# A change to a kernel

A Trainium2 kernel in raw Bass. Each change is traced through the code before it is run; then its result is given, and at the end why.

## The inputs

From the reference program:

~~~python
D_MODEL = 1024
BATCH = 1
SEQ = 256
DEPTH = 1
N_META = 16
BLOCK = 128
PAD_FRONT = BLOCK - N_META
HEAD_DIM = 64
FOX_HEADS = 8
SWA_Q_HEADS = 8
SWA_KV_HEADS = 2
WINDOW = 128
N_BUCKETS = 32
MAX_DISTANCE = 128
D_FF = 2816
EPS = 1e-6
NEG = -1e30
FORGET_BIAS_INIT = 2.0
FOX_W = FOX_HEADS * HEAD_DIM
SWA_QW = SWA_Q_HEADS * HEAD_DIM
SWA_KVW = SWA_KV_HEADS * HEAD_DIM
D_IN = 3 * FOX_W + FOX_HEADS + SWA_QW + 2 * SWA_KVW + 2 * D_MODEL
DEPTH_2 = 2
N_MIXERS = 2
N_A = (DEPTH_2 + 1) // 2
N_B = DEPTH_2 // 2
CHUNK = 128
A_WIDTH = D_MODEL
A_GROUPS = 8
A_GROUP_DIM = A_WIDTH // A_GROUPS
N_HEADS = 8
HEAD_DIM_2 = D_MODEL // N_HEADS // 2
V_HEAD_DIM = 2 * HEAD_DIM_2
QK_WIDTH = N_HEADS * 2 * HEAD_DIM_2
V_WIDTH = N_HEADS * V_HEAD_DIM
Q_BLOCK = 128
ROT_DIM = HEAD_DIM_2 // 4
ROPE_THETA = 500000.0
D_FF_2 = 4 * D_MODEL
PLE_DIM = 256
MAX_POS_OFFSET = 4096
RMS_EPS = 1e-6
LN_EPS = 1e-5
SUBLN_EPS = 1e-5
_drawn_inputs = setup_inputs
def setup_inputs(seed=0):
    out = dict(first_inputs(seed))
    for name, value in second_inputs(seed + 1).items():
        if name != "x":
            out[name + "_2"] = value
    return out
def setup_inputs(seed=0):
    import zlib
    import numpy as np
    out = dict(_drawn_inputs(seed))
    spreads = {}
    factors = {'forget_bias': 28.88,
     'fox_q_norm': 3.124,
     'fox_k_norm': 3.106,
     'swa_q_norm': 5.824,
     'swa_k_norm': 6.53,
     'swa_sinks': 8.0,
     'g_ple_pre_2': 4.957,
     'a_ln_g_2': 3.549,
     'a_ln_b_2': 7.77,
     'b_lam_q1_2': 8.0,
     'b_lam_k1_2': 4.471,
     'b_lam_q2_2': 8.0,
     'b_subln_g_2': 2.701,
     'ple_b_gate_2': 25.636}
    for name, (base, spread) in spreads.items():
        noise = np.random.default_rng([zlib.crc32(name.encode()), seed]).standard_normal(out[name].shape)
        drawn = base * np.exp(spread * noise) if base else spread * noise
        out[name] = __import__('jax').numpy.asarray(drawn.astype(out[name].dtype))
    for name, factor in factors.items():
        out[name] = (out[name] * factor).astype(out[name].dtype)
    return out
~~~

## The kernel

This version passes the check below. Parts that the changes do not touch are left out, as marked.

~~~python
import math
from collections import deque
from contextlib import ExitStack
import numpy as np
import concourse.bass as bass
from concourse import mybir
F32 = mybir.dt.float32
F32R = mybir.dt.float32r
I32 = mybir.dt.int32
ALU = mybir.AluOpType
ACT = mybir.ActivationFunctionType
X = mybir.AxisListType.X
P = 128
D = 1024
SEQ = 256
N_META = 16
D_FF = 2816
D_FF_2 = 4096
HEADS = 8
HD = 64
SWA_KV = 2
WINDOW = 128
N_BUCKETS = 32
MAX_DISTANCE = 128
PLE_DIM = 256
ROT = 16
# ... lines 27 to 31 left out
META = 2
TILES = (0, 1)
ALL_TILES = (0, 1, META)
ROWS = (P, P, N_META)
FIRST_TOKEN = (0, P, SEQ)
KEYS = N_META + SEQ
FOX_D = HD + 2
KC = D // P
COLS = 512
PIECE_K = 2
RAW_SLOTS = 4
SPLIT_SLOTS = 6
FOX_W = HEADS * HD
KV_W = SWA_KV * HD
# ... lines 46 to 54 left out
def bias_selector():
# ... lines 56 to 59 left out
    half = N_BUCKETS // 2
# ... lines 61 to 69 left out
class Queue:
    def __init__(self, sem):
        self.sem, self.count, self.steps, self.reached = sem, 0, [], {}
    def wait(self, *marks):
        for sem, value in marks:
            if self.reached.get(sem.name, 0) < value:
                self.reached[sem.name] = value
                self.steps.append(lambda e, sem=sem, value=value: e.wait_ge(sem, value))
    def run(self, make, *marks):
        self.wait(*marks)
        self.count += 1
        self.steps.append(lambda e: make(e).then_inc(self.sem, 1))
        return (self.sem, self.count)
# ... lines 83 to 85 left out
    def dma(self, out, in_, sem, n, *marks, **kw):
        self.wait(*marks)
        self.steps.append(lambda e: e.dma_start(out, in_, **kw).then_inc(sem, 16))
# ... lines 89 to 92 left out
class Slots:
    def __init__(self, buffers):
        self.free = deque((b, ()) for b in buffers)
    def take(self):
        return self.free.popleft()
    def give(self, buffer, *marks):
        self.free.append((buffer, marks))
class Block:
# ... lines 101 to 104 left out
    def source(self, j):
# ... lines 106 to 109 left out
        self.hi, self.lo, self.ready, self.free, self.scale = hi, lo, {}, {}, {}
    def forget(self, t):
        for key in [key for key in self.ready if key[0] == t]:
# ... lines 113 to 154 left out
def two_blocks(nc, w, out):
    stages, stream = plan(w)
    hold = ExitStack()
    def sb(name, shape, dt=F32, where=hold):
# ... lines 159 to 161 left out
    pe, act, dve, pool, sp = (Queue(sem(n)) for n in ("pe_done", "act_done", "dve_done", "pool_done", "sp_done"))
# ... lines 163 to 174 left out
    temps = Slots([sb(f"temp{i}", [P, HEADS * FOX_D]) for i in range(4)])
# ... lines 176 to 183 left out
    minus_half = sb("minus_half", [P, 16])
# ... lines 185 to 190 left out
    banks = Slots([hold.enter_context(nc.psum_tensor(f"bank{i}", [P, 512], F32)) for i in range(8)])
    h = [h_main[:, 0, :], h_main[:, 1, :], h_meta[:, :]]
    row = [row_main[:, 0, :], row_main[:, 1, :], row_meta[:, :]]
    h_ready = {}
    row_free = {t: () for t in ALL_TILES}
    used = [0]
    def stat(n=1):
        used[0] += n
        assert used[0] <= 1024
        return stats[:, used[0] - n:used[0]]
# ... lines 201 to 207 left out
    def act_fn(o, i, f, *marks, **kw):
        return act.run(lambda e: e.activation(o, i, f, **kw), *marks)
    def tt(o, a, b, op, *marks, q=dve):
        return q.run(lambda e: e.tensor_tensor(o, a, b, op), *marks)
    def ts(o, a, s1, s2, op0, op1, *marks, q=dve):
        return q.run(lambda e: e.tensor_scalar(o, a, s1, s2, op0, op1) if op1 is not None
                     else e.tensor_scalar(o, a, s1, None, op0), *marks)
    def stt(o, a, s, b, op0, op1, *marks):
        return dve.run(lambda e: e.scalar_tensor_tensor(out=o, in0=a, scalar=s, in1=b, op0=op0, op1=op1), *marks)
    def reduce(o, a, op, *marks):
        return dve.run(lambda e: e.tensor_reduce(o, a, X, op), *marks)
    def rsqrt_mean(o, total, n, eps, *marks):
        m = stat(total.shape[1])[0:total.shape[0], :]
        a = ts(m, total, 1.0 / n, eps, ALU.mult, ALU.add, *marks, q=pool)
        return tt(o, m, minus_half[0:total.shape[0], 0:total.shape[1]], ALU.pow, a, half_set, q=pool)
    later = deque()
    def defer(fn, units=3):
        later.append([units, fn])
# ... lines 226 to 246 left out
    def load_next():
        n = len(loads)
        b, j = stream[n]
        marks = splits[n - RAW_SLOTS] if n >= RAW_SLOTS else ()
        loads.append(sp.dma(raw[:, n % RAW_SLOTS, :, 0:b.n], b.source(j), raw_sems[n % RAW_SLOTS],
                            n // RAW_SLOTS + 1, *marks))
    def split_next():
        n = len(splits)
        b, j = stream[n]
        source = raw[:, n % RAW_SLOTS, :, 0:b.n]
        hi, lo = w_hi[:, n % SPLIT_SLOTS, :, 0:b.n], w_lo[:, n % SPLIT_SLOTS, :, 0:b.n]
        former = (released[n - SPLIT_SLOTS],) if n >= SPLIT_SLOTS else ()
        a = act_fn(hi, source, ACT.Copy, loads[n], *former)
        v = tt(lo, source, hi.bitcast(F32), ALU.subtract, a)
        splits.append((a, v))
        if len(loads) < len(stream):
            load_next()
    def advance():
        while len(splits) < min(len(released) + SPLIT_SLOTS, len(stream)):
            split_next()
# ... lines 267 to 276 left out
    gain_sems = [sem(f"gain{i}_loaded") for i in range(3)]
    gain_marks = []
    def load_gain(*marks):
        n = len(gain_marks)
        if n < len(gain_order):
            gain_marks.append(sp.dma(gains_sb[:, n % 3, :], gain_order[n].broadcast_to([P, D]), gain_sems[n % 3], n // 3 + 1, *marks))
    class Gain:
        def __init__(self, n, uses):
            self.n, self.left, self.marks = n, uses, []
        def ap(self, rows, c0=0, n=D):
            return gains_sb[0:rows, self.n % 3, c0:c0 + n]
        def mark(self):
            return gain_marks[self.n]
        def done(self, mark):
            self.marks.append(mark)
            self.left -= 1
            if not self.left:
                load_gain(*self.marks)
    small_sems = [0]
    def small(q, o, i, *marks, **kw):
        small_sems[0] += 1
        return q.dma(o, i, sem(f"small{small_sems[0]}"), 1, *marks, **kw)
    h_ready[0] = small(sp, h_main[:, 0, :], w["x"][0, 0:P, :])
    load_gain()
    h_ready[1] = small(sp, h_main[:, 1, :], w["x"][0, P:SEQ, :])
    h_ready[META] = small(sp, h_meta[:, :], w["meta_tokens"])
    for _ in range(RAW_SLOTS):
# ... lines 304 to 306 left out
    m_id = pool.run(lambda e: e.memset(ident[:, :], 0.0))
    half_set = pool.run(lambda e: e.memset(minus_half[:, :], -0.5))
    def select(o, i, base, cm, pattern, cmp, fill, *marks):
        return pool.run(lambda e: e.affine_select(out=o, in_=i, compare_op=cmp, fill=fill, base=base,
                                                  pattern=pattern, channel_multiplier=cm), *marks)
    ident_set = select(ident[:, :], ident[:, :], 0, 1, [[-1, P]], ALU.not_equal, 1.0, m_id)
    a = pool.run(lambda e: e.memset(flip[:, :], 0.0))
    flip_set = select(flip[:, :], flip[:, :], -(P - 1), 1, [[1, P]], ALU.not_equal, 1.0, a)
    a = pool.run(lambda e: e.memset(causal[:, :], 0.0))
    causal_set = select(causal[:, :], causal[:, :], 0, 1, [[-1, P]], ALU.is_ge, NEG, a)
    a = pool.run(lambda e: e.memset(upto[:, :], 1.0))
    upto_set = select(upto[:, 0:P], upto[:, 0:P], 0, -1, [[1, P]], ALU.is_ge, 0.0, a)
    m_fa = small(pool, fa_raw[:, :, :], w["w_in"][0][:, C_FA:C_FA + HEADS].rearrange("(c p) n -> p c n", p=P))
    m_fb = small(pool, forget_b[:, :], w["forget_bias"].broadcast_to([P, HEADS]))
# ... lines 321 to 327 stand in the diff
        n, c0 = ROWS[t], FIRST_TOKEN[t]
        last = None
        for c in range(0, chunks, 4):
            k = min(4, chunks - c)
            bank, free = banks.take()
            for i in range(k):
                last = turn(bank[:, i * n:(i + 1) * n], source[0:n, (c + i) * P:(c + i + 1) * P], *marks, *free, ident_set)
            got = bank[:, 0:k * n].rearrange("p (c n) -> p c n", n=n)
            hi = to.hi[:, first_chunk + c:first_chunk + c + k, c0:c0 + n]
            lo = to.lo[:, first_chunk + c:first_chunk + c + k, c0:c0 + n]
            a = act_fn(hi, got, ACT.Copy, last, *to.free.get(t, ()))
            v = tt(lo, got, hi.bitcast(F32), ALU.subtract, a)
            banks.give(bank, v)
            for i in range(k):
                to.ready[t, first_chunk + c + i] = (a, v)
        return last
    def products(blocks, x, epilogue, lead=SPLIT_SLOTS, tail=SPLIT_SLOTS):
        pieces = [(b, j) for b in blocks for j in range(b.pieces)]
        held = {}
        def go(b, j, t):
# ... lines 348 to 350 left out
            if (b, t) not in held:
                held[b, t], free = banks.take()
# ... lines 353 to 356 left out
            for i in range(PIECE_K):
                k = k0 + j * PIECE_K + i
                if (t, k) not in operand.ready:
                    flush()
                while (t, k) not in operand.ready:
# ... lines 362 to 365 left out
                mm_quiet(o, xh, wh, j == 0 and i == 0, False, *operand.ready[t, k], *splits[b.at + j])
# ... lines 367 to 388 left out
    def products_by_feature(blocks, epilogue):
        for b in blocks:
            held = []
            for f in range(b.n // P):
                bank, free = banks.take()
                held.append((bank, free))
            for j in range(b.pieces):
                slot = (b.at + j) % SPLIT_SLOTS
                for f, (bank, free) in enumerate(held):
                    if j == 0:
                        pe.wait(*free)
                    for i in range(PIECE_K):
# ... lines 401 to 403 left out
                        pe.wait(*splits[b.at + j], *[m for t in ALL_TILES for m in x_t.ready[t, k]])
# ... lines 405 to 411 left out
                        tick()
                release(mark)
                for t in ALL_TILES:
                    x_t.free[t] = (mark,)
    def square_sum(source, *marks):
        n, width = source.shape
        ss = stat()[0:n, :]
        a = act_fn(junk[0:n, 0:width], source, ACT.Square, *marks, *last_square, accum_out=ss)
# ... lines 420 to 429 stand in the diff
        x_t.forget(t)
# ... lines 431 to 437 stand in the diff
        x_t.scale[t] = (r, rsqrt_of_halves(r, sums, EPS))
        def turn_it():
            for half in range(2):
                last = turn_split(row[t][:, halves[half]], t, 4, x_t, 4 * half, marks[half])
            row_free[t] = (last,)
        defer(turn_it, units)
    def pre_norm_whole(t, gain, units=0):
        n = ROWS[t]
        r = stat()[0:n, :]
        x_t.forget(t)
        sums = [square_sum(h[t][0:n, s], h_ready[t][i]) for i, s in enumerate(halves)]
        p = rsqrt_of_halves(r, sums, EPS)
        marks = [stt(row[t][0:n, s], h[t][0:n, s], r, gain.ap(n, i * COLS, COLS), ALU.mult, ALU.mult, p,
                     gain.mark(), *row_free[t]) for i, s in enumerate(halves)]
        gain.done(marks[1])
        def turn_it():
            for half in range(2):
                last = turn_split(row[t][:, halves[half]], t, 4, x_t, 4 * half, marks[half])
            row_free[t] = (last,)
        defer(turn_it, units)
    parts = {}
    def post_norm_part(t, half, source, mark, bank, gain, then):
        ss, a = square_sum(source, mark)
        tmp, free = temps.take()
        v = tt(tmp[:, 0:COLS], source, gain.ap(P, half * COLS, COLS), ALU.mult, a, gain.mark(), *free)
        if bank is not None:
            banks.give(bank, v)
        parts.setdefault(t, []).append((half, tmp, v, (ss, a)))
        if len(parts[t]) < 2:
            return
# ... lines 468 to 480 stand in the diff
                      sb(f"{name}_hid_lo", [P, D_FF // P, KEYS], F32R, region))
        fresh = region_marks()
        held = {}
        def hidden(b, t, bank, mark):
            n = ROWS[t]
            if b.name[0] == "gate":
                buf, free = temps.take()
                r, scaled = x_t.scale.get(t, (1.0, mark))
                a = act_fn(buf[0:n, 0:b.n], bank[0:n, 0:b.n], ACT.Silu, mark, scaled, *free, scale=r)
                held[t] = (buf, a)
                banks.give(bank, a)
                return
            buf, a = held.pop(t)
            r, scaled = x_t.scale.get(t, (1.0, mark))
            v = stt(buf[0:n, 0:b.n], bank[0:n, 0:b.n], r, buf[0:n, 0:b.n], ALU.mult, ALU.mult, mark, a, scaled)
            banks.give(bank, v)
            def turn_it():
                act.wait(*fresh)
                dve.wait(*fresh)
                temps.give(buf, turn_split(buf, t, b.n // P, hid, b.name[1] * (COLS // P), v))
            defer(turn_it, 4)
        products(stages[name + "_in"], lambda b: (x_t, 0), hidden)
        add_half(name, hid, then)
    def add_half(name, hid, then):
        def residual(b, t, bank, mark):
            n, c = ROWS[t], b.c0
            to = h[t][0:n, c:c + b.n]
            v = stt(to, bank[0:n, 0:b.n], 0.5, to, ALU.mult, ALU.add, mark)
            banks.give(bank, v)
            if b.name[1] == 0:
                h_ready[t] = (v,)
            else:
                h_ready[t] += (v,)
                then(t)
        products(stages[name + "_out"], lambda b: (hid, 0), residual)
    def region_marks():
        return [(q.sem, q.count) for q in (pe, act, dve, pool) if q.count]
    pre = Gain(0, 3)
    for t in ALL_TILES:
# ... lines 520 to 526 stand in the diff
    sel_sb, table_sb = selector[:, 0:U_ALL], selector[:, U_ALL:U_ALL + HEADS]
    a = pool.run(lambda e: e.memset(table_sb, 1.0))
    m_table = small(pool, table_sb[0:N_BUCKETS, :], w["rel_bias_table"], a)
    m_sel = small(pool, sel_sb, w["bias_selector"])
    bias_dram = nc.dram_tensor("bias_rows", [HEADS, U_ALL], F32, kind="Internal").ap()
    bias_marks = []
    def bias_rows():
        for c in range(0, U_ALL, 512):
            n = min(512, U_ALL - c)
            bank, free = banks.take()
            a = mm(bank[0:HEADS, 0:n], table_sb, sel_sb[:, c:c + n], True, True, m_table, m_sel, *free)
            tmp, free = temps.take()
            v = dve.run(lambda e, o=tmp[0:HEADS, 0:n], s=bank[0:HEADS, 0:n]: e.tensor_copy(o, s), a, *free)
            banks.give(bank, v)
            bias_marks.append(small(sp, bias_dram[:, c:c + n], tmp[0:HEADS, 0:n], v))
            temps.give(tmp, bias_marks[-1])
# ... lines 543 to 545 left out
    def hidden_by_feature(b, f, bank, mark):
        kind, i = b.name
        k = i * (COLS // P) + f
        hi, lo = hid.hi[:, k, :], hid.lo[:, k, :]
        got, kept = bank[:, 0:KEYS], silu[:, f, :]
        if kind == "gate":
            silu_ready[f] = act_fn(kept, got, ACT.Silu, mark, *silu_free.get(f, ()))
            banks.give(bank, silu_ready[f])
            return
        v = tt(kept, got, kept, ALU.mult, mark, silu_ready[f])
        banks.give(bank, v)
        a = act_fn(hi, kept, ACT.Copy, v)
        v = tt(lo, kept, hi.bitcast(F32), ALU.subtract, a)
        silu_free[f] = (v,)
        for t in ALL_TILES:
            hid.ready[t, k] = (a, v)
    silu_ready, silu_free = {}, {}
    defer(bias_rows, 16)
# ... lines 564 to 566 left out
    region = ExitStack()
    def rsb(name, shape, dt=F32):
        return sb(name, shape, dt, region)
    fresh = region_marks()
    va, va_m = rsb("va", [P, 2, FOX_W]), rsb("va_meta", [N_META, FOX_W])
    vb, vb_m = rsb("vb", [P, 2, KV_W]), rsb("vb_meta", [N_META, KV_W])
    gates = rsb("gates", [P, 2, 2 * D])
    qa_t, qb_t = rsb("qa_t", [FOX_D, HEADS, SEQ]), rsb("qb_t", [P, 4, SEQ])
    ka_t, kb_t = rsb("ka_t", [FOX_D, HEADS, KEYS]), rsb("kb_t", [P, SWA_KV, KEYS])
# ... lines 576 to 582 stand in the diff
        return bass.AP(bias_dram.tensor, u0, [[1, P], [U_ALL, HEADS], [1, width]])
    bias_loaded = [small(pool, window_b[:, :, :], diagonals(0, 2 * P), *fresh, *bias_marks),
                   small(pool, meta_b[:, 0, :, :], diagonals(U_WINDOW, N_META)),
                   small(pool, meta_b[:, 1, :, :], diagonals(U_WINDOW + U_META, N_META))]
    act.wait(*fresh)
# ... lines 588 to 597 stand in the diff
        v = reduce(ss, sq[0:n, 0:width].rearrange("p (h d) -> p h d", d=HD), ALU.add, a)
        p = rsqrt_mean(r, ss, HD, EPS, v)
        p = ts(r, r, rx, None, ALU.mult, None, p, q=pool)
        buf = sq
        by_head = buf[0:n, 0:heads * stride].rearrange("p (h d) -> p h d", d=stride)[:, :, 0:HD]
        v = tt(by_head, source.rearrange("p (h d) -> p h d", d=HD),
               r.unsqueeze(2).broadcast_to([n, heads, HD]), ALU.mult, p)
        g = head_gains[0:n, gain_i, :].unsqueeze(1).broadcast_to([n, heads, HD])
        if not twice:
            v = tt(by_head, by_head, g, ALU.mult, v, m_hg[gain_i])
        else:
            for c in range(2):
                v2 = tt(buf[0:n, 2 * width:4 * width].rearrange("p (h c d) -> p h c d", c=2, d=HD)[:, :, c, :],
                        by_head, g, ALU.mult, v, m_hg[gain_i])
            v = v2
        return buf, v
    def store_turned(t, buf, c0, chunks, to, col0, mark, scale, ready):
        def turn_it():
            n = ROWS[t]
            bank, free = banks.take()
            last = None
            for i in range(chunks):
                last = turn(bank[:, i * n:(i + 1) * n], buf[0:n, c0 + i * P:c0 + (i + 1) * P], mark, *free)
            a = act_fn(to[:, 0:chunks, col0:col0 + n], bank[:, 0:chunks * n].rearrange("p (c n) -> p c n", n=n),
                       ACT.Copy, last, scale=scale)
            banks.give(bank, a)
            temps.give(buf, last)
            ready.append(a)
        defer(turn_it, 6)
    def store_fox(t, buf, to, col0, mark, scale):
        n = ROWS[t]
        rows = buf[0:n, 0:HEADS * FOX_D].rearrange("p (h d) -> p h d", d=FOX_D)
        one, c = (1, 0) if to is qa_t else (0, 1)
        def turn_it():
            factor = 1 / scale if to is qa_t else -1.0
            v1 = dve.run(lambda e: e.memset(rows[:, :, HD + one:HD + one + 1], 1 / scale), mark)
            v1 = ts(rows[:, :, HD + c], log_f_sum[0:n, t, :], factor, None, ALU.mult, None, v1, *sum_ready)
            def turn_heads():
                last = None
                for g in range(0, HEADS, 4):
                    bank, free = banks.take()
                    for i in range(4):
                        last = turn(bank[0:FOX_D, i * n:(i + 1) * n], rows[:, g + i, :], v1, *free)
# ... lines 641 to 660 stand in the diff
            buf, v = head_norm(t, got, HEADS, 2, False, mark)
            banks.give(bank, v)
            store_turned(t, buf, 0, 4, qb_t, P * t, v, HD ** -0.5, swa_ready)
        elif b.name == "va":
            to = va[:, t, :] if t != META else va_m[:, :]
            rx, scaled = x_t.scale[t]
            a = act_fn(to, got, ACT.Copy, mark, scaled, scale=rx)
            v_ready["fox", t] = a
            banks.give(bank, a)
            if t == META:
                defer(forget_gates, 1)
        elif b.name == "kvb":
            buf, v = head_norm(t, bank[0:n, 0:KV_W], SWA_KV, 3, True, mark)
            store_turned(t, buf, 2 * KV_W, SWA_KV, kb_t, key0[t], v, 1.0, swa_ready)
            to = vb[:, t, :] if t != META else vb_m[:, :]
            a = act_fn(to, bank[0:n, KV_W:2 * KV_W], ACT.Copy, mark, v, scale=x_t.scale[t][0])
            v_ready["swa", t] = a
            banks.give(bank, a)
# ... lines 679 to 685 stand in the diff
    v_fa = tt(fa_lo[:, :, :], fa_raw[:, :, :], fa_hi[:, :, :].bitcast(F32), ALU.subtract, a_fa)
    log_f_ready = {}
    def forget_gates():
        f_bank, free = banks.take()
        for t in ALL_TILES:
            n, c0 = ROWS[t], FIRST_TOKEN[t]
            o = f_bank[0:n, t * HEADS:(t + 1) * HEADS]
            for k in range(KC):
                xh, xl = x_t.hi[:, k, c0:c0 + n], x_t.lo[:, k, c0:c0 + n]
                mm_quiet(o, xh, fa_hi[:, k, :], k == 0, False, v_fa, *free, *x_t.ready[t, k])
                mm_quiet(o, xh, fa_lo[:, k, :], False, False)
                mark = mm(o, xl, fa_hi[:, k, :], False, k == KC - 1)
        fx, fl, fe = stat(3 * HEADS), stat(3 * HEADS), stat(3 * HEADS)
        for t in ALL_TILES:
            n, s = ROWS[t], slice(t * HEADS, (t + 1) * HEADS)
            rx, scaled = x_t.scale[t]
            v = stt(fx[0:n, s], f_bank[0:n, s], rx, forget_b[0:n, :], ALU.mult, ALU.add, mark, m_fb, scaled)
            v1 = ts(fl[0:n, s], fx[0:n, s], -1.0, None, ALU.mult, None, v)
            v2 = tt(fl[0:n, s], fl[0:n, s], fx[0:n, s], ALU.min, v1)
            a = act_fn(fe[0:n, s], fl[0:n, s], ACT.Exp, v2)
            a = act_fn(fe[0:n, s], fe[0:n, s], ACT.Ln, a, bias=1.0)
            log_f_ready[t] = stt(log_f[0:n, t, :], fx[0:n, s], 0.0, fe[0:n, s], ALU.min, ALU.subtract, a)
        banks.give(f_bank, v)
        defer(sum_log_f, 4)
    def sum_log_f():
        bank, free = banks.take()
# ... lines 712 to 719 left out
        for t in ALL_TILES:
            n = ROWS[t]
            v = dve.run(lambda e, o=log_f_sum[0:n, t, :], i=bank[0:n, t * HEADS:(t + 1) * HEADS]:
                        e.tensor_copy(o, i), last)
        banks.give(bank, v)
        sum_ready.append(v)
    def key_parts(t):
        return [(0, N_META, META), (N_META, P, 0)] + ([(N_META + P, P, 1)] if t else [])
    def fox_scores(t, hd):
        keys = N_META + P * (t + 1)
        bank, free = banks.take()
        mm_quiet(bank[:, 0:keys], qa_t[:, hd, P * t:P * t + P], ka_t[:, hd, 0:keys], True, False, *fox_ready, *free)
        last = mm(bank[:, keys - P:keys], ident_r[:, :], causal_r[:, :], False, True, *masks_ready)
        return bank, last, keys
    def swa_scores(t, hd):
        keys = N_META + P * (t + 1)
        c, b, g = hd // 2, HD * (hd % 2), hd // (HEADS // SWA_KV)
        bank, free = banks.take()
        o = bank[:, 0:keys]
        mm_quiet(o, qb_t[b:b + HD, c, P * t:P * t + P], kb_t[b:b + HD, g, 0:keys], True, False, *swa_ready, *free)
        mm_quiet(bank[:, 0:N_META], flip[:, :], meta_b[:, t, hd, :], False, False, flip_set, *bias_loaded)
        last = mm(bank[:, N_META:keys], flip[:, :], window_b[:, hd, P * (1 - t):2 * P], False, True)
        return bank, last, keys
    def softmax(bank, mark, keys, sink, o_sum):
        mx, neg = stat(), stat()
        v = reduce(mx, bank[:, 0:keys], ALU.max, mark)
        if sink is None:
            v = ts(neg, mx, -1.0, None, ALU.mult, None, v)
        else:
            v = ts(neg, mx, sink, -1.0, ALU.max, ALU.mult, v, m_sink)
        pr, free = prob.take()
        if sink is None:
            a = act_fn(pr[:, 0:keys], bank[:, 0:keys], ACT.Exp, v, *free, bias=neg, accum_out=o_sum)
        else:
            part, extra = stat(), stat()
            a = act_fn(pr[:, 0:keys], bank[:, 0:keys], ACT.Exp, v, *free, bias=neg, accum_out=part)
            a2 = act_fn(extra, neg, ACT.Exp, v, bias=sink)
            tt(o_sum, part, extra, ALU.add, a2)
        banks.give(bank, a)
        return pr, a
    def turn_prob(pr, mark, t):
        bank, free = banks.take()
        last = None
        for i, (k0, n, _) in enumerate(key_parts(t)):
# ... lines 764 to 774 stand in the diff
            yield
# ... lines 776 to 782 stand in the diff
                if i == HEADS - 1:
# ... lines 784 to 792 stand in the diff
                        v = (va[:, part, :] if part != META else va_m[:, :])[:, hd * HD:(hd + 1) * HD]
                    else:
# ... lines 795 to 803 stand in the diff
        c0 = 0 if kind == "fox" else FOX_W
        to = row[t][:, c0:c0 + FOX_W].rearrange("p (h d) -> p h d", d=HD)
        v = tt(to, o_bank[:, :].rearrange("p (h d) -> p h d", d=HD), inv.unsqueeze(2).broadcast_to([P, HEADS, HD]),
               ALU.mult, v, last, *row_free[t])
        banks.give(o_bank, v)
        attended[kind, t] = v
        if gates_done:
            turn_kind(kind, t)
    attended, gates_done = {}, []
    def turn_kind(kind, t):
        half = 0 if kind == "fox" else 1
        last = turn_split(row[t][:, halves[half]], t, 4, x_t, 4 * half, attended.pop((kind, t)))
        row_free[t] = (last,)
    products(stages["mix_in"][:3], lambda b: (x_t, 0), mixer_in, tail=0)
    chores.extend(attend(kind, t) for kind in ("fox", "swa") for t in TILES)
    products(stages["mix_in"][3:] + stages["gates"], lambda b: (x_t, 0), mixer_in, lead=0, tail=0)
    for t in TILES:
        x_t.forget(t)
    gates_done.append(True)
    for kind, t in list(attended):
        turn_kind(kind, t)
    def branch(b, t, bank, mark):
        kind, i = b.name
        c = i * COLS + (0 if kind == "fox" else D)
        g = gates[:, t, c:c + COLS]
        a = act_fn(g, g, ACT.Sigmoid, gate_ready[t, c // COLS])
        v = tt(g, bank[:, :], g, ALU.mult, mark, a)
        banks.give(bank, v)
        if kind == "swa":
            y = gates[:, t, i * COLS:(i + 1) * COLS]
            v = tt(y, y, g, ALU.add, v)
            y_ready[t, i] = v
            if i == 1:
                def turn_it():
                    x_t.forget(t)
                    for half in range(2):
                        turn_split(gates[:, t, halves[half]], t, 4, x_t, 4 * half, y_ready[t, half])
                defer(turn_it, 1)
# ... lines 842 to 844 left out
    def mixer_out(b, t, bank, mark):
        to = h[t][:, b.c0:b.c0 + b.n]
# ... lines 847 to 859 left out
    def load_p(layer):
        marks = p_free[0]
        m = small(pool, p_rows[:, :, :], w["p_2"][layer, 0].rearrange("(t p) n -> p t n", p=P), *marks)
        def turn_it():
            for t in TILES:
                p_t.forget(t)
                last = turn_split(p_rows[:, t, :], t, PLE_DIM // P, p_t, 0, m)
            p_free[0] = (last,)
        return turn_it
    p_free = [()]
    def mlp(i, region, pre_next):
# ... lines 871 to 873 left out
        def hidden(b, t, bank, mark):
            buf, free = temps.take()
            r, scaled = x_t.scale[t]
# ... lines 877 to 885 left out
        gain = Gain(gain_at["ffn_post", i], 2)
# ... lines 887 to 890 left out
    def ple(i, then):
        bias, gain = Gain(gain_at["ple_b", i], 4), Gain(gain_at["ple_post", i], 2)
        held = {}
        def gated(b, t, bank, mark):
            kind, c = b.name
            if kind == "gate":
                buf, free = temps.take()
                r, scaled = x_t.scale[t]
# ... lines 899 to 903 left out
            else:
                buf, a = held.pop(t)
                to = row[t][:, c * COLS:(c + 1) * COLS]
# ... lines 907 to 919 left out
    turn_p = load_p(0)
# ... lines 921 to 934 left out
    def gmlp_in(b, t, bank, mark):
        i = b.name[1]
        rx, scaled = x_t.scale[t]
# ... lines 938 to 948 left out
        if i == 3:
            total, minus_mean, ss, r = stat(), stat(), stat(), stat()
# ... lines 951 to 954 left out
            p = rsqrt_mean(r, ss, D, LN_EPS, a)
            v = ts(v_rows, v_rows, minus_mean, r, ALU.add, ALU.mult, p)
            v = tt(v_rows, v_rows, ln_g.ap(P), ALU.mult, v, ln_g.mark())
            ln_g.done(v)
            v = tt(v_rows, v_rows, ln_b.ap(P), ALU.add, v, ln_b.mark())
            ln_b.done(v)
            def mix_tokens():
                mixed = []
                for g0 in range(0, HEADS, 4):
                    bank, free = banks.take()
# ... lines 965 to 967 left out
                    for g in range(g0, g0 + 4):
                        o = act_fn(v_rows[:, g * P:(g + 1) * P], bank[:, (g - g0) * P:(g - g0 + 1) * P],
                                   ACT.Identity, last, m_bs, bias=b_s[:, g:g + 1])
                    banks.give(bank, o)
                    mixed.append(o)
                s_marks[t] = mixed
            defer(mix_tokens, 6)
            return
        def gate_u():
            y = z[:, t, i * COLS:(i + 1) * COLS]
            v = tt(y, y, z[:, t, (i + 2) * COLS:(i + 3) * COLS], ALU.mult, a, s_marks[t][i])
# ... lines 979 to 983 left out
            turn_split(z[:, t, COLS:D], t, 4, x_t, 4, v)
        defer(gate_u, 1)
    s_marks, half_done = {}, {}
    defer(turn_ws, 8)
    defer(turn_p, 1)
    products(stages["gmlp_in"], lambda b: (x_t, 0), gmlp_in)
    mix_post, ffn_pre = Gain(6, 2), Gain(7, 2)
    products(stages["gmlp_out"], lambda b: (x_t, 0),
             lambda b, t, bank, mark: post_norm_part(t, b.name[1], bank[:, :], mark, bank, mix_post,
                                                     lambda t: pre_norm(t, ffn_pre)))
    region.close()
    region = ExitStack()
    ple_pre = Gain(9, 2)
# ... lines 997 to 1002 stand in the diff
    fresh = region_marks()
    qk = rsb("qk_rows", [P, 2, 2 * D])
    vv = rsb("v_rows", [P, 2, D])
# ... lines 1006 to 1012 stand in the diff
    subln = rsb("subln_g", [P, P])
    freq = rsb("frequencies", [P, ROT // 2])
    angles = rsb("angles", [P, 8, 2, ROT // 2])
    dve.wait(*fresh)
    act.wait(*fresh)
    m_pos = small(pool, pos_i[:, :], w["positions_2"][0].rearrange("(t p) -> p t", p=P), *fresh,
                  allow_slow_non_contiguous=True)
    m_lam = [small(pool, lam_in[:, i, :], w[k].broadcast_to([P, HD]))
# ... lines 1021 to 1027 stand in the diff
    v = reduce(lam_sum[:, 0:1], lam_in[:, 0, :], ALU.add, v)
    v = reduce(lam_sum[:, 1:2], lam_in[:, 2, :], ALU.add, v2)
    a = act_fn(lam_exp, lam_sum, ACT.Exp, v)
    v = tt(minus_lam, lam_exp[:, 1:2], lam_exp[:, 0:1], ALU.subtract, a)
    lam_ready = ts(minus_lam, minus_lam, lambda_init, None, ALU.subtract, None, v)
    sub_ready = ts(subln[:, :], subln[:, :], 1.0 - lambda_init, None, ALU.mult, None, m_sub)
    two_pi = 2 * math.pi
    part1 = 6.28125
    part2 = float(np.float32(np.round((two_pi - part1) * 2 ** 20) / 2 ** 20))
    part3 = float(np.float32(two_pi - part1 - part2))
    big = 1.5 * 2.0 ** 23
    pos_f = stat(2)
    v = dve.run(lambda e: e.tensor_copy(pos_f, pos_i[:, :]), m_pos)
    ang, turns, cut, rest = (angles[:, i, :, :] for i in range(4))
    sin_, cos_ = angles[:, 4, :, :], angles[:, 5, :, :]
    for t in TILES:
        v0 = ts(ang[:, t, :], freq[:, :], pos_f[:, t:t + 1], None, ALU.mult, None, v, m_frq)
    trig_ready = []
    for shift, o in ((0.0, sin_), (0.25, cos_)):
        v1 = ts(turns, ang, 1.0 / two_pi, shift, ALU.mult, ALU.add, v0, *trig_ready)
        v1 = ts(turns, turns, big, None, ALU.add, None, v1)
        v1 = ts(turns, turns, big, None, ALU.subtract, None, v1)
        v1 = stt(rest, turns, -part1, ang, ALU.mult, ALU.add, v1)
        v1 = stt(rest, turns, -part2, rest, ALU.mult, ALU.add, v1)
        v1 = stt(rest, turns, -part3, rest, ALU.mult, ALU.add, v1)
        v1 = ts(rest, rest, two_pi * shift, None, ALU.add, None, v1)
        limit = 3.1415925
        v1 = ts(rest, rest, limit, -limit, ALU.min, ALU.max, v1)
        trig_ready = [act_fn(o, rest, ACT.Sin, v1)]
# ... lines 1057 to 1059 left out
    def qkv(b, t, bank, mark):
        i = b.name[1]
        rx, scaled = x_t.scale[t]
        if i >= 4:
            a = act_fn(vv[:, t, (i - 4) * COLS:(i - 3) * COLS], bank[:, :], ACT.Copy, mark, scaled, scale=rx)
            banks.give(bank, a)
            v_marks.append(a)
            return
        a = act_fn(qk[:, t, i * COLS:(i + 1) * COLS], bank[:, :], ACT.Copy, mark, scaled, scale=rx)
# ... lines 1069 to 1074 left out
        shape = [P, 2, 8, ROT // 2]
# ... lines 1076 to 1083 left out
        def turn_it():
            for to, c0, scale in ((q_t, 0, HD ** -0.5), (k_t, D, 1.0)):
# ... lines 1086 to 1089 left out
                a = act_fn(to[:, 4 * i:4 * i + 4, P * t:P * t + P], bank[:, :].rearrange("p (g n) -> p g n", n=P),
                           ACT.Copy, last, scale=scale)
                banks.give(bank, a)
                turned_qk[i].append(a)
        defer(turn_it, 3)
    defer(turn_p, 4)
    products(stages["qkv"], lambda b: (x_t, 0), qkv, tail=0)
    flush()
    def diff_scores(t, hd):
        keys = P * (t + 1)
        bank, free = banks.take()
        last = free[0] if free else ident_set
        for c in range(2):
            b = HD * c
            mm_quiet(bank[:, c * SEQ:c * SEQ + keys], q_t[b:b + HD, hd, P * t:P * t + P], k_t[b:b + HD, hd, 0:keys],
                     True, False, *turned_qk[hd // 4], *free, last)
            last = mm(bank[:, c * SEQ + keys - P:c * SEQ + keys], ident_r[:, :], causal_r[:, :], False, True, *masks_ready)
        mx, neg, total, inv = stat(2), stat(2), stat(2), stat(2)
        got = bank[:, :].rearrange("p (c k) -> p c k", c=2)
        v = reduce(mx, got[:, :, 0:keys], ALU.max, last)
        v = ts(neg, mx, -1.0, None, ALU.mult, None, v)
        pr, free = prob2.take()
        for c in range(2):
            a = act_fn(pr[:, c, 0:keys], got[:, c, 0:keys], ACT.Exp, v, *free, bias=neg[:, c:c + 1],
                       accum_out=total[:, c:c + 1])
        banks.give(bank, a)
        v = dve.run(lambda e: e.reciprocal(inv, total), a)
        w1 = stat()
        v = tt(w1, inv[:, 1:2], minus_lam, ALU.mult, v, lam_ready)
        v = ts(pr[:, 1, 0:keys], pr[:, 1, 0:keys], w1, None, ALU.mult, None, v)
        df, free = diff.take()
        v = stt(df[:, 0:keys], pr[:, 0, 0:keys], inv[:, 0:1], pr[:, 1, 0:keys], ALU.mult, ALU.add, v, *free)
        prob2.give(pr, v)
        return df, v
    def turn_diff(df, mark, t):
        bank, free = banks.take()
        for i in range(t + 1):
            last = turn(bank[:, i * P:(i + 1) * P], df[:, i * P:(i + 1) * P], mark, *free)
        diff.give(df, last)
        dt_, free = diff_t.take()
        a = act_fn(dt_[:, 0:t + 1, :], bank[:, 0:(t + 1) * P].rearrange("p (k n) -> p k n", n=P), ACT.Copy, last, *free)
        banks.give(bank, a)
        return dt_, a
# ... lines 1133 to 1151 stand in the diff
        a = act_fn(sq[:, 0:COLS], o_bank[:, :], ACT.Square, last, *free)
        ss, r = stat(4), stat(4)
        v = reduce(ss, sq[:, 0:COLS].rearrange("p (h d) -> p h d", d=P), ALU.add, a)
        temps.give(sq, v)
        p = rsqrt_mean(r, ss, P, SUBLN_EPS, v)
        to = row[t][:, halves[g]].rearrange("p (h d) -> p h d", d=P)
        v = tt(to, got, r.unsqueeze(2).broadcast_to([P, 4, P]), ALU.mult, p, *row_free[t])
        banks.give(o_bank, v)
        v = tt(to, to, subln[:, :].unsqueeze(1).broadcast_to([P, 4, P]), ALU.mult, v, sub_ready)
        normed[t, g] = v
        if g == 1:
            yield
            yield
            for half in range(2):
                last = turn_split(row[t][:, halves[half]], t, 4, x_t, 4 * half, normed[t, half])
            row_free[t] = (last,)
# ... lines 1168 to 1175 left out
    attn_post, ffn_pre2 = Gain(13, 2), Gain(14, 2)
    products(stages["attn_out"], lambda b: (x_t, 0),
             lambda b, t, bank, mark: post_norm_part(t, b.name[1], bank[:, :], mark, bank, attn_post,
                                                     lambda t: pre_norm(t, ffn_pre2)))
    region.close()
    region = ExitStack()
    ple_pre2 = Gain(16, 2)
    mlp(1, region, lambda t: pre_norm(t, ple_pre2))
# ... lines 1184 to 1190 stand in the diff
    with hold:
        with nc.Block() as block:
            @block.sync
            def _(engine):
                sp.play(engine)
            @block.scalar
            def _(engine):
                act.play(engine)
            @block.vector
            def _(engine):
                dve.play(engine)
            @block.gpsimd
            def _(engine):
                pool.play(engine)
            @block.tensor
            def _(engine):
# ... lines 1207 to 1216 left out
def kernel(**inputs):
# ... lines 1218 to 1224 left out
    for name, a in given.items():
        arrays[f"in_{name}"] = a
        aps[name] = nc.dram_tensor(f"in_{name}", a.shape, mybir.dt.from_np(a.dtype), kind="ExternalInput").ap()
    out = nc.dram_tensor("out_0", (1, SEQ, D), F32, kind="ExternalOutput").ap()
# ... lines 1229 to 1231 left out
~~~

## The check

Each version is built for the chip and then run in the instruction-level simulator with its race detector on. The run must end, and the outputs must be finite and agree with the reference within bounds. A version can fail by a data race, a semaphore race, a deadlock, NaN or inf, wrong values, a read of memory that it has not written, or a refusal by the build. The simulator fills memory that was never written with NaN and refuses most reads of bytes that still belong to an earlier tile.

## Change 1, to the kernel above

~~~diff
--- before.py
+++ after.py
@@ -321,7 +321,6 @@
     m_sink = small(pool, sinks[:, :], w["swa_sinks"].broadcast_to([P, HEADS]))
     m_hg = [small(pool, head_gains[:, i, :], w[k].broadcast_to([P, HD]))
             for i, k in enumerate(("fox_q_norm", "fox_k_norm", "swa_q_norm", "swa_k_norm"))]
-    advance()
     masks_ready = [act_fn(o[:, :], i[:, :], ACT.Copy, m) for o, i, m in
                    ((ident_r, ident, ident_set), (causal_r, causal, causal_set))]
     def turn_split(source, t, chunks, to, first_chunk, *marks):
@@ -420,10 +419,17 @@
         last_square[:] = [a]
         return ss, a
     def rsqrt_of_halves(o, sums, eps):
-        total = stat()[0:o.shape[0], :]
-        p = tt(total, sums[0][0], sums[1][0], ALU.add, sums[0][1], sums[1][1], q=pool)
-        return rsqrt_mean(o, total, D, eps, p)
+        n = o.shape[0]
+        m0, m = stat()[0:n, :], stat()[0:n, :]
+        p = ts(m0, sums[0][0], 1.0 / D, eps, ALU.mult, ALU.add, sums[0][1], q=pool)
+        p = ts(m, sums[1][0], 1.0 / D, m0, ALU.mult, ALU.add, p, sums[1][1], q=pool)
+        return tt(o, m, minus_half[0:n, 0:1], ALU.pow, p, half_set, q=pool)
     halves = (slice(0, COLS), slice(COLS, D))
+    def settle(t, half):
+        if callable(h_ready[t][half]):
+            mark = h_ready[t][half](half)
+            h_ready[t] = (mark, h_ready[t][1]) if half == 0 else (h_ready[t][0], mark)
+        return h_ready[t][half]
     def pre_norm(t, gain, units=4):
         n = ROWS[t]
         marks, sums = [], []
@@ -431,7 +437,7 @@
         for half in range(2):
             s = halves[half]
             marks.append(tt(row[t][0:n, s], h[t][0:n, s], gain.ap(n, half * COLS, COLS), ALU.mult,
-                            h_ready[t][half], gain.mark(), *row_free[t]))
+                            settle(t, half), gain.mark(), *row_free[t]))
         gain.done(marks[1])
         r = stat()[0:n, :]
         sums = [square_sum(h[t][0:n, s], h_ready[t][i]) for i, s in enumerate(halves)]
@@ -468,13 +474,15 @@
         both = parts.pop(t)
         r = stat()
         p = rsqrt_of_halves(r, [x[3] for x in both], EPS)
-        ready = {}
-        for half, tmp, v, _ in both:
+        gain.done(v)
+        both.sort(key=lambda x: x[0])
+        def add(half):
+            _, tmp, v, _ = both[half]
             to = h[t][:, halves[half]]
-            ready[half] = stt(to, tmp[:, 0:COLS], r, to, ALU.mult, ALU.add, p, v)
-            temps.give(tmp, ready[half])
-        gain.done(v)
-        h_ready[t] = (ready[0], ready[1])
+            ready = stt(to, tmp[:, 0:COLS], r, to, ALU.mult, ALU.add, p, v)
+            temps.give(tmp, ready)
+            return ready
+        h_ready[t] = (add, add)
         then(t)
     def glu(name, region, then):
         hid = Operand(sb(f"{name}_hid_hi", [P, D_FF // P, KEYS], F32R, region),
@@ -520,7 +528,10 @@
         h_ready[t] = (h_ready[t], h_ready[t])
     for t in ALL_TILES:
         pre_norm_whole(t, pre)
+    split_next()
+    split_next()
     flush()
+    advance()
     mix_pre = Gain(1, 3)
     region = ExitStack()
     selector = sb("bias_selector_and_table", [N_BUCKETS + 1, U_ALL + HEADS], F32, region)
@@ -576,7 +587,7 @@
     window_b = rsb("window_bias", [P, HEADS, 2 * P])
     meta_b = rsb("meta_bias", [P, 2, HEADS, N_META])
     prob = Slots([rsb(f"prob{i}", [P, KEYS]) for i in range(3)])
-    prob_t = Slots([rsb(f"prob_t{i}", [P, 3, P]) for i in range(2)])
+    prob_t = Slots([rsb(f"prob_t{i}", [P, 3, P]) for i in range(3)])
     log_f = rsb("log_f", [P, 3, HEADS])
     log_f_sum = rsb("log_f_sum", [P, 3, HEADS])
     def diagonals(u0, width):
@@ -588,10 +599,13 @@
     dve.wait(*fresh)
     key0 = (N_META, N_META + P, 0)
     v_ready, gate_ready = {}, {}
-    def head_norm(t, source, heads, gain_i, twice, mark, stride=HD):
+    fox_rows = [gates[:, :, :].rearrange("p t c -> p (t c)")[:, i * HEADS * FOX_D:(i + 1) * HEADS * FOX_D]
+                for i in range(5)]
+    fox_turned = []
+    def head_norm(t, source, heads, gain_i, twice, mark, stride=HD, buf=None):
         n = ROWS[t]
         width = heads * HD
-        sq, free = temps.take()
+        sq, free = temps.take() if buf is None else (buf, ())
         rx, scaled = x_t.scale[t]
         a = act_fn(sq[0:n, 0:width], source, ACT.Square, mark, scaled, *free, scale=rx)
         ss, r = stat(heads)[0:n, :], stat(heads)[0:n, :]
@@ -641,20 +655,20 @@
                     a = act_fn(to[:, g:g + 4, col0:col0 + n],
                                bank[0:FOX_D, 0:4 * n].rearrange("p (c n) -> p c n", n=n), ACT.Copy, last, scale=scale)
                     banks.give(bank, a)
-                temps.give(buf, last)
+                fox_turned.append(last)
                 fox_ready.append(a)
-            defer(turn_heads, 1)
+            defer(turn_heads, 4)
         defer(turn_it, 4)
     fox_ready, swa_ready, sum_ready = [], [], []
     def mixer_in(b, t, bank, mark):
         n = ROWS[t]
         got = bank[0:n, 0:b.n]
         if b.name == "ka":
-            buf, v = head_norm(t, got, HEADS, 1, False, mark, FOX_D)
+            buf, v = head_norm(t, got, HEADS, 1, False, mark, FOX_D, fox_rows.pop())
             banks.give(bank, v)
             store_fox(t, buf, ka_t, key0[t], v, 1.0)
         elif b.name == "qa":
-            buf, v = head_norm(t, got, HEADS, 0, False, mark, FOX_D)
+            buf, v = head_norm(t, got, HEADS, 0, False, mark, FOX_D, fox_rows.pop())
             banks.give(bank, v)
             store_fox(t, buf, qa_t, P * t, v, HD ** -0.5)
         elif b.name == "qb":
@@ -679,7 +693,7 @@
         else:
             i = b.name[1]
             rx, scaled = x_t.scale[t]
-            v = ts(gates[:, t, i * COLS:(i + 1) * COLS], got, rx, None, ALU.mult, None, mark, scaled)
+            v = ts(gates[:, t, i * COLS:(i + 1) * COLS], got, rx, None, ALU.mult, None, mark, scaled, *fox_turned)
             gate_ready[t, i] = v
             banks.give(bank, v)
     a_fa = act_fn(fa_hi[:, :, :], fa_raw[:, :, :], ACT.Copy, m_fa)
@@ -764,11 +778,11 @@
             last = turn(bank[0:n, i * P:(i + 1) * P], pr[:, k0:k0 + n], mark, *free)
         prob.give(pr, last)
         pt, free = prob_t.take()
-        v = dve.run(lambda e, o=pt[0:N_META, 0, :], s=bank[0:N_META, 0:P]: e.tensor_copy(o, s), last, *free)
+        act_fn(pt[0:N_META, 0, :], bank[0:N_META, 0:P], ACT.Copy, last, *free)
         k = t + 1
-        a = act_fn(pt[:, 1:1 + k, :], bank[:, P:P + P * k].rearrange("p (k n) -> p k n", n=P), ACT.Copy, v)
+        a = act_fn(pt[:, 1:1 + k, :], bank[:, P:P + P * k].rearrange("p (k n) -> p k n", n=P), ACT.Copy, last, *free)
         banks.give(bank, a)
-        return pt, a
+        return pt, (a,)
     sums = {kind: stat(2 * HEADS) for kind in ("fox", "swa")}
     def attend(kind, t):
         while len(fox_ready if kind == "fox" else swa_ready) < len(ALL_TILES) + len(TILES):
@@ -776,7 +790,7 @@
         o_bank, o_free = banks.take()
         total = sums[kind][:, t * HEADS:(t + 1) * HEADS]
         scored, turned = {}, {}
-        for i in range(HEADS + 3):
+        for i in range(HEADS + 4):
             if i < HEADS:
                 sc = fox_scores(t, i) if kind == "fox" else swa_scores(t, i)
                 scored[i] = softmax(*sc, None if kind == "fox" else sinks[:, i:i + 1], total[:, i:i + 1])
@@ -784,9 +798,9 @@
                     all_summed = [(act.sem, act.count), (dve.sem, dve.count)]
             if 2 <= i < HEADS + 2:
                 turned[i - 2] = turn_prob(*scored.pop(i - 2), t)
-            if i >= 3:
-                hd = i - 3
-                pt, mark = turned.pop(hd)
+            if i >= 4:
+                hd = i - 4
+                pt, marks = turned.pop(hd)
                 ks = key_parts(t)
                 for j, (_, n, part) in enumerate(ks):
                     if kind == "fox":
@@ -795,9 +809,9 @@
                         g = hd // (HEADS // SWA_KV)
                         v = (vb[:, part, :] if part != META else vb_m[:, :])[:, g * HD:(g + 1) * HD]
                     last = mm(o_bank[:, hd * HD:(hd + 1) * HD], pt[0:n, j, :], v, j == 0, j == len(ks) - 1,
-                              mark, *o_free, *[v_ready[kind, p] for _, _, p in ks])
+                              *marks, *o_free, *[v_ready[kind, p] for _, _, p in ks])
                 prob_t.give(pt, last)
-            if i < HEADS + 2:
+            if i < HEADS + 3:
                 yield
         inv = stat(HEADS)
         v = dve.run(lambda e: e.reciprocal(inv, total), *all_summed)
@@ -997,6 +1011,7 @@
     mlp(0, region, lambda t: pre_norm(t, ple_pre))
     region.close()
     attn_pre = Gain(12, 2)
+    turn_p = load_p(1)
     ple(0, lambda t: pre_norm(t, attn_pre))
     lambda_init = 0.8 - 0.6 * math.exp(-0.3)
     region = ExitStack()
@@ -1006,7 +1021,7 @@
     q_t, k_t = rsb("q_t", [P, HEADS, SEQ]), rsb("k_t", [P, HEADS, SEQ])
     prob2 = Slots([rsb(f"prob2_{i}", [P, 2, SEQ]) for i in range(3)])
     diff = Slots([rsb(f"diff{i}", [P, SEQ]) for i in range(4)])
-    diff_t = Slots([rsb(f"diff_t{i}", [P, 2, P]) for i in range(2)])
+    diff_t = Slots([rsb(f"diff_t{i}", [P, 2, P]) for i in range(3)])
     rot = [rsb(f"rot{i}", [P, 2, 8, ROT // 2]) for i in range(4)]
     pos_i = rsb("positions", [P, 2], I32)
     lam_in = rsb("lambda_in", [P, 4, HD])
@@ -1021,7 +1036,6 @@
              for i, k in enumerate(("b_lam_q1_2", "b_lam_k1_2", "b_lam_q2_2", "b_lam_k2_2"))]
     m_sub = small(pool, subln[:, :], w["b_subln_g_2"].broadcast_to([P, P]))
     m_frq = small(pool, freq[:, :], w["frequencies"].broadcast_to([P, ROT // 2]))
-    turn_p = load_p(1)
     lam_sum, lam_exp, minus_lam = stat(2), stat(2), stat()
     v = tt(lam_in[:, 0, :], lam_in[:, 0, :], lam_in[:, 1, :], ALU.mult, m_lam[0], m_lam[1])
     v2 = tt(lam_in[:, 2, :], lam_in[:, 2, :], lam_in[:, 3, :], ALU.mult, m_lam[2], m_lam[3])
@@ -1133,19 +1147,19 @@
     def attend_diff(t, g):
         scored, turned = {}, {}
         o_bank, o_free = banks.take()
-        for i in range(4 + 3):
+        for i in range(4 + 4):
             if i < 4:
                 scored[i] = diff_scores(t, 4 * g + i)
             if 2 <= i < 6:
                 turned[i - 2] = turn_diff(*scored.pop(i - 2), t)
-            if i >= 3:
-                j = i - 3
+            if i >= 4:
+                j = i - 4
                 dt_, mark = turned.pop(j)
                 for k in range(t + 1):
                     last = mm(o_bank[:, j * P:(j + 1) * P], dt_[:, k, :], vv[:, k, (4 * g + j) * P:(4 * g + j + 1) * P],
                               k == 0, k == t, mark, *o_free, *v_marks)
                 diff_t.give(dt_, last)
-            if i < 6:
+            if i < 7:
                 yield
         got = o_bank[:, :].rearrange("p (h d) -> p h d", d=P)
         sq, free = temps.take()
@@ -1184,7 +1198,8 @@
     region.close()
     stored = []
     def store(t):
-        stored.append(small(sp, out[0, t * P:(t + 1) * P, :], h[t], *h_ready[t]))
+        for half in range(2):
+            stored.append(small(sp, out[0, t * P:(t + 1) * P, halves[half]], h[t][:, halves[half]], settle(t, half)))
     ple(1, store)
     flush()
     sp.wait(*stored)
~~~

### Trace

1. Hunks in order.
 - `advance()` leaves the preamble. Two `split_next()` calls and one `advance()` now stand around the `flush()` after `pre_norm_whole`. This touches raw, w_hi, w_lo, and the ACT, DVE and SP queues.
 - `rsqrt_of_halves` uses two Pool `ts` and one Pool `pow`, with new stat columns m0 and m.
 - `settle` is new, and `pre_norm` calls it. `post_norm_part` stores `(add, add)` in `h_ready`, so the residual stt is emitted later. This touches h and temps.
 - prob_t goes from 2 to 3 slots.
 - `fox_rows` are five slices of `gates`, and `head_norm` takes an optional `buf`. `fox_turned` replaces `temps.give`, `turn_heads` is deferred by 4, and the gates write waits on `*fox_turned`.
 - `turn_prob` makes its meta copy on ACT. `attend` lags one trip more.
 - `load_p(1)` moves before `ple(0)`.
 - diff_t goes from 2 to 3 slots, and `attend_diff` lags one trip more.
 - `store` makes one DMA per half, which is two more semaphores.

2. Splits. Does anything index `splits` before it is filled? Between the old and new place stand the constants, `pre_norm_whole` and its turned rows. `turn_split` uses ident, row and banks, and no weight piece. The first two splits have n=0 and 1, loads 0 and 1 and no `former`; each then calls `load_next` with n=4 and n=5, whose marks are `splits[0]` and `splits[1]`, just appended. `advance()` goes on to 6 before any printed `products`. Every mark names an instruction already emitted, so no queue cycle can form here.

3. SP order. The third `gain.done` in `pre_norm_whole` now queues its gain load ahead of raw loads 4 to 9. That load waits on DVE stt marks, which need h, gain 0 and the Pool chain. All of these come from SP transfers issued earlier, so no loop closes.

4. Pool arithmetic: `p = ts(m, sums[1][0], 1.0 / D, m0, ALU.mult, ALU.add, p, sums[1][1], q=pool)`. The first ts gives s0/D+eps and the second gives s1/D+m0, which equals the old (s0+s1)/D+eps. Is an AP legal as second scalar beside an immediate? m0 is fp32 [n,1] in SBUF. The kernel already passes the AP `rx` as a scalar on Pool and mixes an AP with -1.0 on DVE. The Trainium skill's VectorE page describes a scalar operand as an immediate or a [P,1] operand, but does not settle Pool separately. The exact AP position on Pool is a small open risk. Each Pool step waits on the Pool mark before it, as the GPSIMD page warns is needed when different cores' partitions are read. Stat use is two columns, the same as the old total and m.

5. `settle`, run by hand. At the second part for tile 0, `both` has two entries and `p` is the Pool mark. After sorting, `both[0]` is half 0. `then(0)` calls `pre_norm`. At half 0, `h_ready[0][0]` is callable; the stt waits p and v, gives temp A back with its mark, and `h_ready` becomes (mark, add). The row multiply waits on that mark. At half 1 the second stt is emitted and `h_ready` becomes two marks. Only then does `square_sum(h[t][0:n, s], h_ready[t][i])` read it, so no callable reaches a wait. Inside `add`, `v` and `tmp` are local, so each half waits on its own product.

6. Could another reader meet a callable? The printed post-norm callers pass `pre_norm` or, through `ple(1, store)`, `store`. `add_half` assigns fresh tuples. The bodies at 847–859, 887–890 and 907–919 are left out, so their callbacks rest on the printed `then` arguments.

7. `gain.done(v)` now comes earlier. `v` is the later half's DVE product, and the DVE count reaching it also covers the earlier product. The stt in `add` reads tmp, not the gain. Refilling that slot is ordered.

8. Fox rows. Gates holds 2·2048 = 4096 floats a partition, and five slices of 528 take 2640. Users are three `ka` epilogues and two `qa`, agreeing with `len(ALL_TILES) + len(TILES)`, so `pop` runs exactly five times. Flattening (t c) is contiguous. Who writes first? ACT Square writes columns 0 to 511 behind `act.wait(*fresh)`. DVE then writes 64 columns per head, and `turn_it` fills columns 64 and 65. The PE read of 66 columns waits on v1. Nothing unwritten is read.

9. Gates over fox rows. The write has `mark, scaled, *fox_turned`, expanded when the epilogue is emitted. Are all five marks in the list by then? Each append follows deferral 4 and then 4. Between the first three mix_in blocks and gates stand `stages["mix_in"][3:]`. By the epilogue names these are the rest of qa, ka, va, qb, kvb: two blocks with 4 pieces each (KC 8 over PIECE_K 2), over two or three tiles, about 20 unit steps. Gates block 0 then needs its own pieces before an epilogue. Eight ticks fit. Even if only the head of `later` counted down, two qa tails would cost about 16. The tick code at 226–246 and `plan` are left out, so this is margin and not proof.

10. Do PE marks cover all accesses to those rows? Each `last` waits on v1, which is behind the DVE normalisation and the ACT Square. The final transpose's count covers earlier ones, since the TensorE page states matmuls complete in program order. Overwriting afterwards is safe once the mark is listed.

11. `turn_prob`. ACT makes both copies after `last, *free`. The first reads bank[0:16, 0:128], written by the meta transpose. The tuple holds only the second mark. Does it cover the first? Every `act.run` adds one to act_done and the PSUM page gives ScalarE a strict FIFO, so that count includes the meta copy. `banks.give(bank, a)` is covered likewise. The removed DVE wait carried nothing else: the DVE reductions, o_sum and reciprocal name their own marks.

12. `attend` slots. i=2 takes pt for head 0, i=3 for head 1, and i=4 for head 2 before head 0 is given back: three live, three slots. i=5 retakes slot 0 behind its PE mark. i=9 turns head 7; i=11 (the last) consumes head 7. Yields stop at i=10. prob still peaks at three, at i=2.

13. `attend_diff`. i=4 holds three diff_t slots of three. i=5 turns the last head and i=7 consumes head 3, with yields up to i=6. diff keeps four slots.

14. `load_p(1)`. Its p_rows DMA waits on `p_free[0]`, read at the call. `defer(turn_p, 1)` ran ahead of gmlp, long before, so it holds the last PE transpose. p_t is rewritten only by the callback at `defer(turn_p, 4)`, after `ple(0)` is emitted. The new name binding replaces nothing used in between.

15. `store`. Each half's DMA waits on its own settled stt, and the four DMAs cover both tiles and both halves. Two added semaphores are small against the 256 on the core, of which some are reserved.

16. Space. prob_t grows 1536 bytes and diff_t 1024, in regions whose full totals are left out; growth is small.

17. Weighing. No printed line breaks. The riskiest new access is the gates write over the fox rows. `*fox_turned` closes it, provided all five appends precede the first gates epilogue, which the block counts favour. The unseen callbacks and the Pool scalar form come next. The forecast is a pass.

Verdict before the run: it passes the check (chance of passing: 86 in 100).

### Result

The version passed the check.

## Why change 1 passed

A near version failed with a data race:

~~~text
PsumBankConflict: PSUM bank conflict (core 0): Activation READ(bank7) and the earlier DVE READ(bank7) both use PSUM bank 7, partitions 0-31, and nothing orders them: the earlier instruction is DVE instruction #215 and engine Activation is only synchronized with DVE instructions through #214.
Prior Instruction I-3860 : DVE TensorCopy wait:S[pe_done]>=581 out=[dt.float32@prob_t0_set:[[384, 16], [1, 128]]] in=[dt.float32@bank7_set:[[512, 16], [1, 128]]]  update:S[dve_done]++1
[cut]
~~~

From that version to this one:

~~~diff
--- before.py
+++ after.py
@@ -466,7 +466,7 @@
         ss, a = square_sum(source, mark)
         tmp, free = temps.take()
-        v = tt(tmp[:, 0:COLS], source, gain.ap(P, half * COLS, COLS), ALU.mult, mark, gain.mark(), *free)
+        v = tt(tmp[:, 0:COLS], source, gain.ap(P, half * COLS, COLS), ALU.mult, a, gain.mark(), *free)
         if bank is not None:
-            banks.give(bank, v, a)
+            banks.give(bank, v)
         parts.setdefault(t, []).append((half, tmp, v, (ss, a)))
         if len(parts[t]) < 2:
@@ -779,9 +779,9 @@
         prob.give(pr, last)
         pt, free = prob_t.take()
-        v = dve.run(lambda e, o=pt[0:N_META, 0, :], s=bank[0:N_META, 0:P]: e.tensor_copy(o, s), last, *free)
+        act_fn(pt[0:N_META, 0, :], bank[0:N_META, 0:P], ACT.Copy, last, *free)
         k = t + 1
         a = act_fn(pt[:, 1:1 + k, :], bank[:, P:P + P * k].rearrange("p (k n) -> p k n", n=P), ACT.Copy, last, *free)
-        banks.give(bank, v, a)
-        return pt, (v, a)
+        banks.give(bank, a)
+        return pt, (a,)
     sums = {kind: stat(2 * HEADS) for kind in ("fox", "swa")}
     def attend(kind, t):
~~~

The easiest place to break was `turn_prob`, where two copies read one PSUM bank. In the near version, DVE `e.tensor_copy(o, s)` read `bank[0:N_META, 0:P]`, while the ACT copy of `bank[:, P:P + P * k]` waited on `last, *free` and not on `v`. Both became ready at the same PE mark. The message names the DVE TensorCopy into prob_t0, from bank7, partitions 0-31, and says Activation is synchronized with DVE only through #214, one short of #215. The Activation side is likely that second copy, since its text is cut.

Disjoint columns do not help. The message objects to two reads in one bank and quadrant, and the Trainium skill's PSUM page says the same of ScalarE read against VectorE read, so the two agree.

The passing version makes both copies with `act_fn(...)`. One engine reads the bank, and `banks.give(bank, a)` with `(a,)` covers both because ScalarE is strict FIFO. Before the change, the wait on `v` kept the two engines apart.

The same rule likely applies to `post_norm_part`. There the near version let the DVE `tt` wait on `mark` while the ACT Square read the same source (not run to that point). The passing kernel waits on `a`.

On a chip. No chip run of this version is shown, and a pass in the simulator leaves that open.

The trace in hindsight. The forecast was right, and step 11 came nearest to deciding it: it found that one ACT mark covers both copies. It tested counts and slot reuse but omitted that the removed wait on `v` had also kept DVE and ACT from reading one bank together, and that two ACT reads need no such wait. The final step named the gates write as the riskiest access instead.

Recounted, one sentence is false as written: step 11's "The removed DVE wait carried nothing else", since that wait also kept the DVE and ACT reads of the bank apart; it does no harm here, because both copies are now on ACT. 

Step 9 rested on left-out tick and plan lines, and step 6 on unseen callbacks. The pass settles, in the build and the simulator, the Pool `ts` form in step 4, the five `fox_turned` marks in step 9 and the space in step 16.

To carry over. When a wait between two engines' reads of one PSUM bank and quadrant is removed, check that both reads move to one engine or stay ordered, even if they read disjoint columns.
